# A change to a kernel

A Trainium2 kernel in raw Bass. Each change is traced through the code before it is run; then its result is given, and at the end why.

## The inputs

From the reference program:

~~~python
D_MODEL = 2048
BATCH = 1
SEQ = 512
DEPTH = 1
DEC_BATCH = 8
DEC_SEQ = 1
PAST_LEN = 1024
PAGE_SIZE = 128
HEAD_DIM = 64
N_HEADS = (D_MODEL // 2) // HEAD_DIM
N_KV = N_HEADS // 4
Q_PER_KV = N_HEADS // N_KV
ATTN_W = N_HEADS * HEAD_DIM
KV_W = 2 * N_KV * HEAD_DIM
CMP_BLOCK = 32
CMP_STRIDE = 16
CMP_R = CMP_BLOCK // CMP_STRIDE
CMP_HIDDEN = 2 * HEAD_DIM
SEL_BLOCK = 64
SEL_TOPN = 16
WINDOW = 512
SEL_Q_BLOCK = 64
WIN_Q_BLOCK = 128
SELECT_FORCE = 1.0e4
ATTN_SCALE = HEAD_DIM ** -0.5
D_INNER = D_MODEL // 2
SSM_HEAD_DIM = 64
N_SSM_HEADS = D_INNER // SSM_HEAD_DIM
N_SSM_GROUPS = 2
SSM_HEADS_PER_GROUP = N_SSM_HEADS // N_SSM_GROUPS
D_STATE = 128
CONV_W = 4
CONV_DIM = D_INNER + 2 * N_SSM_GROUPS * D_STATE
SSD_CHUNK = 256
MIX_W = ATTN_W + D_INNER
D_FF = 4 * D_MODEL
IN_SPLITS = (ATTN_W, KV_W, KV_W, KV_W, 3 * N_HEADS, D_INNER, CONV_DIM, N_SSM_HEADS)
IN_COLS = sum(IN_SPLITS)
NORM_EPS = 1e-5
kernel_name = 'nsa_ssd_parallel_hybrid_step'
~~~

The reference program's inputs, by name, type and shape:

~~~text
x_prompt: float32 [1, 512, 2048]
x_sample: float32 [8, 1, 2048]
cache_kv_cmp: float32 [1, 80, 128, 2, 4, 64]
cache_kv_sel: float32 [1, 80, 128, 2, 4, 64]
state_kv_win: float32 [1, 8, 512, 2, 4, 64]
state_conv: float32 [1, 8, 3, 1536]
state_ssm: float32 [1, 8, 16, 64, 128]
page_table: int32 [8, 8]
ln_mix: float32 [1, 2048]
w_in: float32 [1, 2048, 5184]
cmp_pe: float32 [1, 2, 32, 64]
cmp_w1: float32 [1, 2, 32, 64, 128]
cmp_b1: float32 [1, 2, 128]
cmp_w2: float32 [1, 2, 128, 64]
cmp_b2: float32 [1, 2, 64]
conv_w: float32 [1, 4, 1536]
conv_b: float32 [1, 1536]
dt_bias: float32 [1, 16]
a_log: float32 [1, 16]
d_skip: float32 [1, 16]
ssm_norm: float32 [1, 1024]
w_out: float32 [1, 2048, 2048]
ln_mlp: float32 [1, 2048]
w_up: float32 [1, 2048, 8192]
w_down: float32 [1, 8192, 2048]
ln_final: float32 [2048]
~~~

## The kernel

This version passes the check below. Parts that the changes do not touch are left out, as marked.

~~~python
from contextlib import ExitStack
import concourse.bass as bass
from concourse import mybir
F32 = mybir.dt.float32
F32R = mybir.dt.float32r
I32 = mybir.dt.int32
U32 = mybir.dt.uint32
ALU = mybir.AluOpType
ACT = mybir.ActivationFunctionType
AX = mybir.AxisListType
P = 128
D_MODEL = 2048
SEQ = 512
NB = 8
NT = SEQ + NB
HN = NT // 2
KT = D_MODEL // P
# ... lines 18 to 21 left out
HD = 64
# ... lines 23 to 26 left out
CHID = 2 * HD
# ... lines 28 to 36 left out
DFF = 4 * D_MODEL
# ... lines 38 to 44 left out
PK, PN = 4, 256
# ... lines 46 to 48 left out
IN_PIECES = IN_BLOCKS * (KT // PK)
GD_PIECES = KT // PK
OUT_BLOCKS = D_MODEL // PN
OUT_PIECES = OUT_BLOCKS * (MIX // P // PK)
FC = 1024
N_CHUNK = DFF // FC
UP_BLOCKS, DOWN_BLOCKS = FC // PN, D_MODEL // PN
UP_PIECES, DOWN_PIECES = UP_BLOCKS * (KT // PK), DOWN_BLOCKS * (FC // P // PK)
CHUNK_PIECES = UP_PIECES + DOWN_PIECES
OUT0 = IN_PIECES + GD_PIECES
MLP0 = OUT0 + OUT_PIECES
R_LNMIX, R_LNMLP, R_LNFIN, R_SSMN, R_CB, R_CW, R_B1, R_B2K = 0, 16, 32, 48, 56, 68, 116, 118
class Chain:
    def __init__(self, eng, sem):
        self.eng, self.sem, self.n = eng, sem, 0
    def step(self, ins):
        self.n += 1
        ins.then_inc(self.sem, 1)
        return ins
    def settle(self):
        self.eng.wait_ge(self.sem, self.n)
class Part:
    def __init__(self, sem, base):
        self.sem, self.base = sem, base
    def __call__(self, n):
        return self.sem, n + self.base
def build_program(nc, i, o):
    with ExitStack() as ctx:
        def sem(name):
            return ctx.enter_context(nc.semaphore(name))
        def series(name, *parts):
            shared, base_ = sem(name), 0
# ... lines 81 to 88 stand in the diff
        p_half, p_silu = series("p_act_done", ("p_half", 2), ("p_silu", 2))
        a_gate, a_mask = series("a_act_done", ("a_gate", 2), ("a_mask", 2))
        n_q, nc_max, nc_p, nc_Tc, n_imp1, n_drop = series("n_dve_first", ("n_q", 1), ("nc_max", 1), ("nc_p", 2), ("nc_Tc", 2), ("n_imp1", 1), ("n_drop", 1))
        nc_s, nc_T, n_imp = series("n_pe_first", ("nc_s", 1), ("nc_T", 1), ("n_imp", 2))
        n_max, n_pd = series("n_dve_last", ("n_max", 2), ("n_pd", 3))
        n_oc, n_o, n_mix = series("n_dve_end", ("n_oc", 4), ("n_o", 2), ("n_mix", 8))
        d_u, d_ln, e_dd, d_xa, f_z, d_te, d_btok = series("d_act_done", ("d_u", 1), ("d_ln", 2), ("e_dd", 1), ("d_xa", 12), ("f_z", 8), ("d_te", 2), ("d_btok", 2))
        d_xp, d_e, d_acs, d_diag, d_conv, d_dta, d_ae, d_xdt, d_cbm = series("d_dve_done", ("d_xp", 1), ("d_e", 2), ("d_acs", 4), ("d_diag", 4), ("d_conv", 12), ("d_dta", 1), ("d_ae", 1), ("d_xdt", 8), ("d_cbm", 2))
        d_ct, d_T, d_xT, d_bT, d_cb, d_st = series("d_pe_done", ("d_ct", 1), ("d_T", 2), ("d_xT", 8), ("d_bT", 2), ("d_cb", 2), ("d_st", 8))
        f_so, f_sq, f_rms = series("f_act_done", ("f_so", 2), ("f_sq", 8), ("f_rms", 2))
        f_T, f_sum = series("f_pe_done", ("f_T", 2), ("f_sum", 8))
        f_g, f_mix = series("f_dve_done", ("f_g", 8), ("f_mix", 8))
        arena = ctx.enter_context(nc.sbuf_tensor("arena", [P, 53200], F32))
        base = nc.sbuf_base - 53200 * 4
        limit = 53200 * 4
        def at(name, shape, off, dt=F32):
            n = 4
            for s in shape[1:]:
                n *= s
            assert off + n <= limit, (name, off + n, limit)
            return nc.alloc_sbuf_tensor_at(name, shape, dt, offset=base + off)
        TILE = NT * 4
        M_CONST, M_RING = 0, 12288
        M_RAW, M_HI, M_LO = M_RING, M_RING + 16384, M_RING + 24576
        M0 = M_RING + 32768
        A0, A1, A2, A3, A4 = (M0 + n * KT * TILE for n in range(5))
        MF = A2 + NTILE * TILE
        ident = at("ident", [P, P], 0)
        ones = at("ones", [P, P], 512)
        pcol = at("pcol", [P, P], 1024)
        rstd_bc = at("rstd_bc", [P, 2, HN], 1536)
        small = at("small", [P, 64], 1536 + TILE)
        idx_c = at("idx_c", [P, 4], 3872, U32)
        idx_s = at("idx_s", [P, NB], 3904, U32)
        kc_T = at("kc_T", [P, 2, NB, 64], 4096)
        kcp_T = at("kcp_T", [P, 2, 32], 8192)
        bias1 = at("bias1", [P, 2], 8448)
        w_raw = at("w_raw", [P, N_RAW, PK, PN], M_RAW)
        w_hi = at("w_hi", [P, N_SPLIT, PK, PN], M_HI, F32R)
        w_lo = at("w_lo", [P, N_SPLIT, PK, PN], M_LO, F32R)
        h_hi = at("h_hi", [P, KT, NT], A0, F32R)
        h_lo = at("h_lo", [P, KT, NT], A1, F32R)
        proj = at("proj", [P, NTILE, 2, HN], A2)
        pt = proj[:].rearrange("p t h n -> p t (h n)")
        vc = at("vc", [64, NB, 256], MF)
# ... lines 134 to 143 stand in the diff
        block = ctx.enter_context(nc.Block())
        cmask = at("cmask", [P, P], 8704)
        causT = at("causT", [P, P], 9216)
        b2v_bc = at("b2v_bc", [P, HD], 9728)
        cmpmask = at("cmpmask", [P, 4, 32], 9984)
        same_grp = at("same_grp", [P, P], 10496)
        sel_mat = at("sel_mat", [64, 17], 11008)
        own_batch = at("own_batch", [P, NB], 11104)
        dskip = at("dskip", [P, 8], 11136)
        hpar = at("hpar", [P, 4], 11168)
        blk_no = at("blk_no", [P, 17], 11200)
        valid0 = at("valid0", [P, 1], 11296)
        eps_col = at("eps_col", [P, 1], 11328)
        blk_i = at("blk_i", [P, 17], 11360, I32)
        pidx = at("pidx", [P, 4], 11456, I32)
        ptab_c = at("ptab_c", [P, 4], 11488, I32)
        ptab_s = at("ptab_s", [P, NB], 11520, I32)
        sel_m2 = at("sel_m2", [64, 17], 11552)
        prow = at("prow", [P, P], MF + 9984)
        pe_row = at("pe_row", [32, P], MF + 10496)
        peT = at("peT", [P, 32], MF + 11008)
        w2 = at("w2", [P, 2, HD], MF + 11136)
        small_ld, pool_c, pe_par, par_c = sem("small_ld"), sem("pool_c"), sem("pe_par"), sem("par_c")
        dve_ch, act_ch, pool_ch = sem("dve_ch"), sem("act_ch"), sem("pool_ch")
        w1_ld, tab_ld, idx_rdy = sem("w1_ld"), sem("tab_ld"), sem("idx_rdy")
        SMALL_LOADS = []
        def rows(src, lo, n):
            SMALL_LOADS.append((prow[lo:lo + n, :], src))
# ... lines 172 to 190 left out
        def const_sp(e):
# ... lines 192 to 199 left out
            for dst, src in SMALL_LOADS:
                e.dma_start(dst, src, allow_slow_non_contiguous=True).then_inc(small_ld, 16)
            e.wait_ge(seg_ld, 16)
            e.dma_start(w1[:].rearrange("p c r j f -> p c (r j) f"),
                        i["cmp_w1"].rearrange("a c (l j) d f -> (a j d) c l f", j=2)).then_inc(w1_ld, 16)
        def const_pool(e, ch):
# ... lines 206 to 211 left out
            ch.step(e.memset(ident[:], 0.0))
            keep(ident[:], ALU.not_equal, 1.0, 0, 1, [[-1, P]])
            ch.settle()
            e.memset(ones[:], 1.0).then_inc(pool_c, 1)
        def const2_pool(e, ch):
# ... lines 217 to 220 left out
            for tile, v in ((cmask, 0.0), (causT, 1.0), (cmpmask, 0.0), (same_grp, 1.0), (sel_mat, 1.0),
                            (sel_m2, 1.0), (own_batch, 1.0), (valid0, 1.0), (small, 1.0), (eps_col, EPS)):
# ... lines 223 to 254 left out
            ch.step(e.tensor_copy(pcol[:], PS[:, 0, 0:P]))
            e.tensor_copy(peT[:], PS[:, 1, 0:32]).then_inc(par_c, 1)
            ch.settle()
        def bias_dve(e):
            e.wait_ge(pe_par, 3)
            e.tensor_tensor(bias1[:], PS[:, 4, 0:2], pcol[:, R_B1:R_B1 + 2], ALU.add).then_inc(par_c, 1)
        def const_pe(e):
            e.wait_ge(pool_c, 2)
            e.wait_ge(small_ld, 16 * N_SMALL)
            e.transpose(PS[:, 0, 0:P], prow[:], ident[:]).then_inc(pe_par, 1)
            e.transpose(PS[:, 1, 0:32], pe_row[:], ident[0:32, 0:32]).then_inc(pe_par, 1)
        def bias_pe(e):
            e.wait_ge(w1_ld, 16)
            for c in range(2):
                for l in range(16):
                    last = e.matmul(PS[:, 4, c:c + 1], w1[:, c, l // 8, l % 8, :], peT[:, c * 16 + l:c * 16 + l + 1],
                                    start=(l == 0), stop=(l == 15))
            last.then_inc(pe_par, 1)
        N_ST = 4
        seg_ld, c_order = sem("seg_ld"), sem("c_order")
        c_turned, c_ev_act, c_ev_dve = sem("c_turned"), sem("c_ev_act"), sem("c_ev_dve")
        c_prod, c_half, c_sum, c_silu, c_w2, c_kout, c_vout = (
# ... lines 277 to 283 stand in the diff
            for t in range(N_ST):
                if t == 0:
                    e.wait_ge(idx_rdy, 4)
                else:
                    e.wait_ge(c_order, 8 * t)
                e.indirect_dma_start(
                    out=seg_raw[:].rearrange("p j c d -> p (j c d)"), out_offset=None, in_=rows_c,
                    in_offset=bass.IndirectOffsetOnAxis(ap=idx_c[:, t:t + 1], axis=0)).then_inc(seg_ld, 16)
        def compress_pe(e):
            e.wait_ge(par_c, 1)
            def turn(t):
                for cg in range(8):
                    e.wait_ge(c_order, 8 * t + cg + 1)
                    for h in range(2):
                        f = (t * 8 + cg) * 2 + h
                        if f >= 4:
                            e.wait_ge((c_ev_act, c_ev_dve)[h], f // 2 - 1)
                        for x in range(4):
                            j = 2 * (4 * h + x)
                            last = e.transpose(PS[:, f % 4, x * P:x * P + P],
                                               seg_ord[:, cg, j:j + 2, :].rearrange("p j d -> p (j d)"), ident[:])
                        last.then_inc(c_turned, 1)
            def products(t):
                e.wait_ge(c_ev_act, 8 * (t + 1))
                e.wait_ge(c_ev_dve, 8 * (t + 1))
                for r in (1, 0):
                    for c in range(2):
# ... lines 311 to 314 left out
                        for j in range(8):
                            last = e.matmul(PS[:, 4 + 2 * c + r, :], w1[:, c, r, j, :],
                                            segT[:, t % 2, 4 * c:4 * c + 4, j, :],
                                            start=(j == 0), stop=(j == 7))
                        last.then_inc(c_prod, 1)
# ... lines 320 to 334 left out
            for t in range(N_ST):
                if t + 1 < N_ST:
# ... lines 337 to 342 left out
            second_layer(N_ST - 1)
        def turned_copy(t, h, copy, done, e):
            if t >= 2:
                e.wait_ge(c_prod, 4 * (t - 1))
            for cg in range(8):
                f = (t * 8 + cg) * 2 + h
                e.wait_ge(c_turned, f + 1)
                copy(segT[:, t % 2, cg, 4 * h:4 * h + 4, :],
                     PS[:, f % 4, :].rearrange("p (j s) -> p j s", j=4)).then_inc(done, 1)
        def compress_act(e):
            copy = lambda out, in_: e.activation(out, in_, ACT.Copy)
            turned_copy(0, 0, copy, c_ev_act, e)
            for t in range(N_ST):
                if t + 1 < N_ST:
                    turned_copy(t + 1, 0, copy, c_ev_act, e)
                for c in range(2):
                    e.wait_ge(c_prod, 4 * t + c + 1)
# ... lines 360 to 363 left out
                for c in range(2):
# ... lines 365 to 367 left out
                    e.activation(hid_s[:, c, :, 0:NCMP_S], hid[:, c, :, 0:NCMP_S], ACT.Silu,
                                 bias=bias1[:, c:c + 1]).then_inc(c_silu, 1)
        def compress_dve(e):
# ... lines 371 to 388 left out
                    e.tensor_copy(seg_ord[:, cg], seg_raw[:, :, cg, :]).then_inc(c_order, 1)
            order(0)
            turned_copy(0, 1, copy, c_ev_dve, e)
            bias_dve(e)
            for t in range(N_ST):
                if t + 1 < N_ST:
                    order(t + 1)
                    turned_copy(t + 1, 1, copy, c_ev_dve, e)
                if t:
                    outputs(t - 1)
                for c in range(2):
                    e.wait_ge(c_prod, 4 * t + 3 + c)
                    e.wait_ge(c_half, 2 * t + 1 + c)
                    if t:
                        e.wait_ge(c_silu, 2 * t)
                    e.tensor_tensor(hid[:, c, :, 0:NCMP_S],
                                    PS[:, 4 + 2 * c, :].rearrange("p (g n) -> p g n", n=64)[:, :, 0:NCMP_S],
                                    second[:, c, :, 1:64], ALU.add).then_inc(c_sum, 1)
            outputs(N_ST - 1)
        x_ld = sem("x_ld")
        xs_ld = [sem(f"xs_ld{n}") for n in range(5)]
        diag = at("diag", [P, 4, P], A2 + 49152)
# ... lines 411 to 446 stand in the diff
                e.scalar_tensor_tensor(out=h_lo[:, k, :], in0=psf[:, s * 512:s * 512 + NT],
# ... lines 448 to 453 stand in the diff
            for t in range(5):
                e.wait_ge(xs_ld[t], 16)
            for k in range(KT):
                s = 2 * (k % 3)
                if k >= 3:
                    e.wait_ge(*x_lo(k - 2))
                for t in range(4):
# ... lines 461 to 466 stand in the diff
        w_land = [sem(f"w_land{n}") for n in range(N_RAW)]
        win_out = sem("win_out")
        w_hi_rdy, w_lo_rdy, w_used = sem("w_hi_rdy"), sem("w_lo_rdy"), sem("w_used")
        g_out = sem("g_out")
        def load_piece(e, n, n0, parts, first=False):
            if not first:
                e.wait_ge(w_lo_rdy, n - N_RAW + 1)
            assert len(parts) == 2
            for dst, src in parts:
                e.dma_start(dst, src).then_inc(w_land[n0 % N_RAW], 16)
        def split_views(n0, paired):
            hi, lo, raw = w_hi[:, n0 % N_SPLIT], w_lo[:, n0 % N_SPLIT], w_raw[:, n0 % N_RAW]
            if not paired:
                return [(hi, lo, raw)]
            place = lambda w: w.rearrange("p k (m a d) -> p k m a d", m=2, a=2)
            return [(place(hi)[:, :, :, a, :], place(lo)[:, :, :, a, :],
                     raw[:, :, a * P:a * P + P].rearrange("p k (m d) -> p k m d", m=2)) for a in range(2)]
        def hi_piece(e, n, n0, uses, first=False, paired=False):
            e.wait_ge(w_land[n0 % N_RAW], 32 * uses)
            if not first:
                e.wait_ge(w_used, n - N_SPLIT + 1)
            for a, (hi, _, raw) in enumerate(split_views(n0, paired)):
# ... lines 489 to 495 left out
        def mul_piece(e, n, n0, bank, hi, lo, k0, first, last, tiles=2):
            e.wait_ge(w_lo_rdy, n + 1)
            s = n0 % N_SPLIT
            for k in range(PK):
                for m in range(tiles):
                    st, sp = first and k == 0, last and k == PK - 1
# ... lines 502 to 511 left out
        def proj_sp(e):
            wq = w_in[:, 0:1024].rearrange("(k p) (gp a r n) -> p k gp a r n", p=P, gp=2, a=2, r=2)
            n = 0
            for blk in range(4):
                for kp in range(4):
                    s = n % N_RAW
                    if n % 2:
                        b = n // 2
                        e.dma_start(o["kv_win_s"][0, b, 0:WIN - 1], i["state_kv_win"][0, b, 1:WIN]).then_inc(win_out, 16)
                    load_piece(e, n, n, [
                        (w_raw[:, s, :, a * P:a * P + P],
                         wq[:, kp * PK:kp * PK + PK, blk // 2, a, blk % 2]) for a in range(2)], first=n < N_RAW)
                    n += 1
            def regular(n, blocks, col0):
                with e.Fori(0, blocks // 2) as it:
                    for z in range(8):
                        s = z % N_RAW
                        col = it * (2 * PN) + (col0 + (z // 4) * PN)
                        src = pair_src(w_in, (z % 4) * PK, bass.ds(col, PN))
                        load_piece(e, it * 8 + (n + z), z, [
                            (w_raw[:, s, 2 * y:2 * y + 2, :], src[y]) for y in range(2)])
            regular(16, 6, C_KV)
            regular(16 + 24, 10, C_Z)
            for kp in range(4):
                n = IN_PIECES + kp
                rows_k = slice(kp * PK * P, (kp + 1) * PK * P)
                load_piece(e, n, n, [
# ... lines 539 to 547 stand in the diff
            hi_piece(e, IN_PIECES + 2, 2, IN_PIECES // 4 + 1)
# ... lines 549 to 558 stand in the diff
            with e.Fori(Q_PIECES // 8, IN_BLOCKS // 2) as it:
                for z in range(2, 10):
                    lo_piece(e, it * 8 + z, z)
                    if z in (5, 9):
                        for m in range(2):
                            proj_out(e, it * 4 + (2 * (z // 8) + m), 4 * (z // 8) + 2 * m)
            lo_piece(e, IN_PIECES + 2, 2)
            lo_piece(e, IN_PIECES + 3, 3)
# ... lines 567 to 578 stand in the diff
                    e.wait_ge(g_out, it * 4 + (2 * half - 2))
                    block(it * 8 + 4 * half, 4 * half, 4 * half)
            e.wait_ge(g_out, 2 * IN_BLOCKS - 2)
            for kp in range(GD_PIECES):
                n = IN_PIECES + kp
                mul_piece(e, n, n, 0, h_hi, h_lo, kp * PK, kp == 0, kp == 3, tiles=1)
        kv_tok = at("kv_tok", [P, 4, 3 * KVW], A1)
        kvs_tok = at("kvs_tok", [NB, 3 * KVW], A1 + 24576)
        xl_tok = at("xl_tok", [3 + NB, CONV_DIM], M_HI)
        cmp_rows_out = sem("cmp_rows_out")
        r_turned, r_act, r_dve, q_scaled, rows_out = (
            sem(n) for n in ("r_turned", "r_act", "r_dve", "q_scaled", "rows_out"))
        R_FILLS = []
        for c in range(3):
            for t in range(4):
                R_FILLS.append((kv_tok[:, t, c * KVW:(c + 1) * KVW], P,
                                [pt[:, T_KC + 4 * c + x, t * P:t * P + P] for x in range(4)]))
        for c in range(3):
            R_FILLS.append((kvs_tok[:, c * KVW:(c + 1) * KVW], NB,
                            [pt[:, T_KC + 4 * c + x, SEQ:NT] for x in range(4)]))
        for c in range(3):
            R_FILLS.append((xl_tok[:, c * 512:(c + 1) * 512], 3 + NB,
                            [pt[:, T_X + 4 * c + x, SEQ - 3:NT] for x in range(4)]))
        def rows_pe(e):
            e.wait_ge(g_out, NTILE)
            for f, (_, n, srcs) in enumerate(R_FILLS):
                if f >= 8:
                    e.wait_ge((r_act, r_dve)[f % 2], f // 2 - 3)
                for x, src in enumerate(srcs):
                    last = e.transpose(PS[0:n, f % 8, x * P:x * P + P], src, ident[:])
# ... lines 609 to 639 left out
        segp = at("segp", [32, STRIDE, 8, HD], A0)
        segp_ord = at("segp_ord", [32, 8, STRIDE, HD], M_RING)
        w1p = at("w1p", [P, 2, 16, CHID], A0)
        segp_T = at("segp_T", [P, 8, 8, 32], A2 + T_KC * TILE)
# ... lines 644 to 664 left out
        def cmp_p_pe(e):
            e.wait_ge(*p_order(1))
            for cg in range(8):
                if cg >= 4:
                    e.wait_ge(*p_ev(cg - 3))
                for j in range(8):
                    last = e.transpose(PS[:, cg % 4, j * 32:j * 32 + 32],
                                       segp_ord[:, cg, 2 * j:2 * j + 2, :].rearrange("p j d -> p (j d)"),
                                       ident[0:32, 0:32])
# ... lines 674 to 692 left out
        def cmp_p_act(e):
# ... lines 694 to 697 left out
            for c in range(2):
                e.wait_ge(*p_sum(c + 1))
                e.activation(hidp_s[:, c, :, 0:NCMP_P], hid_p[:, c, :, 0:NCMP_P], ACT.Silu,
                             bias=bias1[:, c:c + 1]).then_inc(p_silu.sem, 1)
# ... lines 702 to 723 left out
        mixf = at("mixf", [P, KT, NT], A0)
# ... lines 725 to 730 left out
        prob = at("prob", [P, 2, 2, SEQ], A0)
        probT = at("probT", [P, 2, 2, SEQ], A0 + 8192)
        o_sc = at("o_sc", [P, 2, 8, HD], A0 + 16384)
        pc = [at(f"pc{x}", [P, 16, 32], (A0 + 20480, A0)[x]) for x in range(2)]
        pc_e = [at(f"pc_e{x}", [P, 16, 32], (A0 + 22528, A0 + 2048)[x]) for x in range(2)]
        pcT = at("pcT", [P, 4, P], A0 + 24576)
        vbd = at("vbd", [P, NKV, 4, HD], A0 + 26624)
# ... lines 738 to 754 left out
        def gate_pe(e):
# ... lines 756 to 758 left out
            for qt in range(4):
                e.transpose(PS[:, 0, qt * 48:qt * 48 + 48], pt[0:48, T_GD, qt * P:qt * P + P], ident[0:48, 0:48])
            e.transpose(PS[0:NB, 0, 192:240], pt[0:48, T_GD, SEQ:NT], ident[0:48, 0:48]).then_inc(a_gT, 1)
        def gate_act(e):
# ... lines 763 to 766 left out
            e.activation(id_r[:], ident[:], ACT.Copy).then_inc(a_mask.sem, 1)
        def att_cmp_pe(e):
# ... lines 769 to 780 left out
            for g in range(NKV):
# ... lines 782 to 784 left out
                for r in range(4):
                    last = e.transpose(PS[:, 1, r * P:r * P + P],
                                       pc_e[g % 2][:, 4 * r:4 * r + 4, :].rearrange("p t n -> p (t n)"), ident[:])
# ... lines 788 to 797 left out
        def att_cmp_dve(e, ch):
# ... lines 799 to 810 left out
            def normed(g):
# ... lines 812 to 815 left out
                ch.step(e.reciprocal(rc, dn))
# ... lines 817 to 853 left out
        def att_pe(e):
# ... lines 855 to 866 left out
            def turn(u):
# ... lines 868 to 872 left out
                for b in range(2):
                    for k in range(qt + 1):
                        last = e.transpose(PS[:, 4 + b, k * P:k * P + P], prob[:, u % 2, b, k * P:k * P + P], ident[:])
# ... lines 876 to 897 left out
        def att_act(e):
            for u in range(NU):
# ... lines 900 to 906 left out
                for b in range(2):
                    e.wait_ge(as_max, 2 * u + b + 1)
                    e.activation(prob[:, u % 2, b, 0:w], PS[:, 2 * (u % 2) + b, 0:w], ACT.Exp,
                                 bias=negmax[:, h % 2, 2 * qt + b:2 * qt + b + 1],
                                 accum_out=den[:, h % 2, 2 * qt + b:2 * qt + b + 1]).then_inc(as_exp, 1)
# ... lines 912 to 920 left out
        def att_dve(e, ch):
# ... lines 922 to 931 left out
            def head_out(h):
                e.wait_ge(as_exp, 8 * (h + 1))
                ch.step(e.reciprocal(rec[:, h % 2], den[:, h % 2]))
# ... lines 935 to 957 left out
        def att_pool(e):
            e.wait_ge(ac_done, NKV)
            for h in range(NH):
                e.wait_ge(as_out, h + 1)
                dst = att[:, :, h * HD:h * HD + HD]
                for b in range(2):
                    if b:
                        e.wait_ge(att_add, 2 * h + 1)
                    src = o_sc[:, h % 2].rearrange("p (t b) d -> p t b d", b=2)[:, :, b, :]
                    e.tensor_tensor(dst, dst, src, ALU.add).then_inc(att_rdy if (h, b) == (NH - 1, 1) else att_add, 1)
# ... lines 968 to 970 left out
        def att_mix_pe(e):
            e.wait_ge(att_rdy, 1)
            for t in range(8):
                if t >= 4:
                    e.wait_ge(m_out, t - 3)
                for qt in range(4):
                    last = e.transpose(PS[:, MIX_BANK[t % 4], qt * P:qt * P + P], att[:, qt, t * P:t * P + P], ident[:])
# ... lines 978 to 985 left out
        sel_x = at("sel_x", [P, 8, KVW], A2)
        SEL = (sel_t[:, 0], sel_t[:, 1], sel_x[:])
        o_t = at("o_t", [NH, NB, 256], A2 + 16384)
        win_t = at("win_t", [P, NS, 4, 256], A1)
        qz = at("qz", [P, 2, NB, P], A2 + T_KC * TILE)
        kT_s = at("kT_s", [P, 2, 2, 1024], A2)
        kT_w = at("kT_w", [P, 2, 2, SEQ], A1 + 16384)
        pr_s = at("pr_s", [P, 1032], A2 + 24576)
        pr_w = at("pr_w", [P, SEQ], A2 + 28736)
        pT_s = at("pT_s", [P, 8, P], A2 + 30784)
        pT_w = at("pT_w", [P, 4, P], A2 + 34880)
        diag_n = at("diag_n", [P, P], A2 + 36928)
        o_s = at("o_s", [P, P], A2 + 37440)
        swapm = at("swapm", [P, P], A2 + 37952)
        pnz = at("pnz", [NB, P], A2 + 38464)
# ... lines 1001 to 1074 left out
        def smp_pe(e):
            e.wait_ge(m_out, 8)
            e.wait_ge(*nc_p(2))
            e.transpose(PS[0:NCMP_S, 5, 0:P], pn[:, 0:NCMP_S], ident[:])
            e.transpose(PS[0:NCMP_S, 5, P:2 * P], pg[:, 0:NCMP_S], ident[:]).then_inc(nc_T.sem, 1)
# ... lines 1080 to 1085 left out
            for k in range(12):
                last = e.transpose(PS[:, 2, P + 24 * k:P + 24 * k + 24], cst[:, k * P:k * P + P], ident[0:24, 0:24])
            last.then_inc(d_ct.sem, 1)
            def fill(b):
# ... lines 1090 to 1092 left out
                for x in range(6):
# ... lines 1094 to 1096 left out
                    for y in range(4):
                        if x < 4:
                            src = sel_t[:, s, 4 * (x % 2) + y, (x // 2) * P:(x // 2) * P + P]
                        else:
                            src = win_t[:, sw, y, (x - 4) * P:(x - 4) * P + P]
                        last = e.transpose(PS[:, 5 + f % 3, y * P:y * P + P], src, ident[:])
# ... lines 1103 to 1121 left out
            for y in range(8):
                e.transpose(PS[:, 5 + y // 4, (y % 4) * P:(y % 4) * P + P], pr_s[:, y * P:y * P + P], ident[:])
            for y in range(4):
                e.transpose(PS[:, 7, y * P:y * P + P], pr_w[:, y * P:y * P + P], ident[:])
# ... lines 1126 to 1141 left out
            for gp in range(2):
                for b in range(NB):
                    last = e.transpose(PS[:, 4 + gp, b * NH:b * NH + NH], o_t[:, b, gp * P:gp * P + P], ident[0:NH, 0:NH])
# ... lines 1145 to 1158 left out
        def smp_cmp_act(e):
            e.wait_ge(*nc_max(1))
            e.activation(pn[:, 0:NCMP_S], PS[:, 3, 0:NCMP_S], ACT.Exp, bias=smax[:, 0:1],
                         accum_out=sden[:, 0:1]).then_inc(nc_exp, 1)
        def smp_act(e):
# ... lines 1164 to 1166 left out
            e.activation(pr_w[:], PS[:, 4, :], ACT.Exp, bias=smax[:, 2:3], accum_out=sden[:, 2:3]).then_inc(n_exp, 1)
            e.wait_ge(*n_max(2))
            e.activation(pr_s[:, 0:1025], pr_s[:, 0:1025], ACT.Exp, bias=smax[:, 1:2],
                         accum_out=sden[:, 1:2]).then_inc(n_exp, 1)
            e.wait_ge(n_pT, 1)
            e.activation(pT_s[:].rearrange("p y n -> p (y n)"), psf[:, 5 * 512:7 * 512], ACT.Copy).then_inc(n_pTc, 1)
        def q_dve(e, ch):
# ... lines 1174 to 1185 left out
            e.tensor_copy(swapm[:, 0:HD], ident[:, HD:P])
            e.tensor_copy(swapm[:, HD:P], ident[:, 0:HD]).then_inc(n_q.sem, 1)
        def smp_dve(e, ch):
# ... lines 1189 to 1191 left out
            ch.step(e.reciprocal(srec[:, 0:1], sden[:, 0:1]))
# ... lines 1193 to 1229 left out
            ch.step(e.reciprocal(srec[:, 1:3], sden[:, 1:3]))
# ... lines 1231 to 1236 left out
            e.tensor_scalar(diag_n[:], ident[:], pr_s[:, 1024:1025], None, ALU.mult).then_inc(n_pd.sem, 1)
# ... lines 1238 to 1252 left out
            for half in range(2):
                for a in range(2):
                    src = (o_s[:] if a == half else PS[:, 1, 0:P])[half * HD:half * HD + HD, :]
                    for gp in range(2):
                        c0 = 8 * gp + 4 * a + half
                        e.tensor_copy(
                            mixf[half * HD:half * HD + HD, 4 * gp + 2 * a:4 * gp + 2 * a + 2, SEQ:NT],
                            src.rearrange("p (b h) -> p h b", h=NH)[:, c0:c0 + 3:2, :]).then_inc(n_mix.sem, 1)
# ... lines 1261 to 1263 left out
        c_tmp = at("c_tmp", [P, 2, NT], A0 + 8 * TILE)
        xdt = at("xdt", [P, NC, DI], A2 + 24960)
        st = at("st", [P, NC, DI], M_RING)
        cst = at("cst", [3 * NB, CONV_DIM], A0 + 8 * TILE)
# ... lines 1268 to 1283 left out
        sp = [at(f"sp{n}", [P, NT], A0 + 8 * TILE + 6144 + TILE * n) for n in range(5)]
        XR = A2 + 16384
# ... lines 1286 to 1295 left out
        ssm_rms = at("ssm_rms", [P, 2, NT], A2 + (T_X + 8) * TILE)
# ... lines 1297 to 1363 left out
        def dt_dve(e, ch):
# ... lines 1365 to 1376 left out
            ch.step(e.reciprocal(ex, u))
# ... lines 1378 to 1395 left out
            for c in range(NC):
                e.tensor_scalar(diag_e[R, c, :], ident[R, R], acs[R, c * P + P - 1:c * P + P], None,
# ... lines 1398 to 1486 left out
        def ssd_prep_act(e, b):
# ... lines 1488 to 1496 left out
            if b:
                for k in CONV_AT[b]:
                    e.wait_ge(*d_conv(k + 1))
                    e.activation(xa[:, k, :], c_tmp[:, k % 2, :], ACT.Silu,
                                 bias=pcol[:, R_CB + k:R_CB + k + 1]).then_inc(d_xa.sem, 1)
# ... lines 1502 to 1520 left out
        def ssd_pe(e):
            e.wait_ge(*n_mix(8))
            e.wait_ge(*d_acs(NC))
            for c in range(NC):
                e.transpose(PS[:, 0, c * 32:c * 32 + 16], pt[R, T_GD, c * P:c * P + P], ident[R, R])
                last = e.transpose(PS[:, 0, c * 32 + 16:c * 32 + 32], acs[R, c * P:c * P + P], ident[R, R])
# ... lines 1527 to 1530 left out
            for f in range(2 * NC):
# ... lines 1532 to 1535 left out
                for x in range(4):
                    last = e.transpose(PS[:, 2 + f % 2, x * P:x * P + P], xa[:, 4 * half + x, c * P:c * P + P], ident[:])
                last.then_inc(d_xT.sem, 1)
            e.wait_ge(*d_xa(12))
            for f in range(2):
                for x in range(4):
                    last = e.transpose(PS[:, 4 + f, x * P:x * P + P],
                                       xa[:, 8 + x % 2, (2 * f + x // 2) * P:(2 * f + x // 2) * P + P], ident[:])
# ... lines 1544 to 1609 left out
        def step_diag(e, b):
            if b:
                e.wait_ge(e_bc, b + 1)
            e.tensor_tensor(diag_b[:], ident[:].unsqueeze(1).to_broadcast([P, 4, P]),
# ... lines 1614 to 1637 left out
        def ssd_end_pe(e):
            e.wait_ge(d_stc, 2 * NC)
            e.wait_ge(h_ebc, NH)
            for k in range(8):
                last = e.transpose(PS[:, k // 4, (k % 4) * P:(k % 4) * P + P], st[:, NC - 1, k * P:k * P + P], ident[:])
# ... lines 1643 to 1656 left out
            turn_x(e, KT)
        sqb = at("sqb", [P, 2, NT], A1)
        def ssd_end_act(e, ch):
# ... lines 1660 to 1663 left out
            for k in range(8):
# ... lines 1665 to 1667 left out
                e.activation(sqb[:, k % 2, :], mixf[:, 8 + k, :], ACT.Square).then_inc(f_sq.sem, 1)
# ... lines 1669 to 1672 left out
            take_x(e, KT)
# ... lines 1674 to 1679 left out
        def norm_rms(e, g):
            e.activation(ssm_rms[:, g].rearrange("p (h n) -> p h n", h=2), PS[:, 4 + 2 * g:6 + 2 * g, 0:HN],
                         ACT.Sqrt, scale=1.0 / (DI // NG), bias=eps_col[:]).then_inc(f_rms.sem, 1)
# ... lines 1683 to 1686 left out
        def normed_groups(e, ch, g):
            e.wait_ge(*f_rms(g + 1))
            ch.step(e.reciprocal(ssm_rms[:, g], ssm_rms[:, g]))
# ... lines 1690 to 1694 left out
        x_r = [at(f"x_r{t}", [P, D_MODEL], off) for t, off in enumerate((A2, A2 + 8192, M_RING + 24576, MF))]
        xs_r = at("xs_r", [4 * NB, D_MODEL // 4], A2 + T_GD * TILE)
        x_acc = at("x_acc", [P, KT, 2, HN], A3)
        xf = x_acc[:].rearrange("p t h n -> p t (h n)")
        mix_hi = at("mix_hi", [P, KT, NT], A1, F32R)
        mix_lo = at("mix_lo", [P, KT, NT], A2, F32R)
        h2_hi = at("h2_hi", [P, KT, NT], A4, F32R)
        h2_lo = at("h2_lo", [P, KT, NT], A0, F32R)
# ... lines 1703 to 1706 left out
        relu = at("relu", [P, 2, 2, HN], A2)
        sqr = at("sqr", [P, 2, NT], A2 + 2 * TILE)
        y_0 = at("y_0", [P, KT, NT], A4)
        y_out = at("y_out", [P, 4, D_MODEL], A0)
        ys_out = at("ys_out", [NB, D_MODEL], A2 + 16384)
# ... lines 1712 to 1716 left out
        G_MLP0 = G_OUT0 + KT
        G_CHUNK = FC // P + KT
# ... lines 1719 to 1726 left out
        def out_sp(e):
            e.wait_ge(*f_T(2))
            for blk in range(OUT_BLOCKS):
                for kp in range(4):
                    n = OUT0 + 4 * blk + kp
                    src = pair_src(w_o, kp * PK, slice(blk * PN, blk * PN + PN))
                    load_piece(e, n, n, [(w_raw[:, n % N_RAW, 2 * y:2 * y + 2, :], src[y]) for y in range(2)])
        def out_pe(e):
            e.wait_ge(r_acc, KT + 1)
            for blk in range(OUT_BLOCKS):
                if blk >= 2:
                    e.wait_ge(g_out, G_OUT0 + 2 * (blk - 1))
                for kp in range(4):
                    n = OUT0 + 4 * blk + kp
                    if blk == 0:
                        e.wait_ge(m_lo, PK * (kp + 1))
                    elif (blk, kp) == (1, 0):
                        e.wait_ge(*f_rms(2))
                    mul_piece(e, n, n, 4 * (blk % 2), mix_hi, mix_lo, kp * PK, kp == 0, kp == 3)
            e.wait_ge(g_out, G_MLP0 - 2)
            e.wait_ge(o_sum, KT)
# ... lines 1748 to 1750 left out
        def out_act(e):
# ... lines 1752 to 1765 left out
            e.activation(rstd_bc[:], PS[:, 0:2, 0:HN], ACT.Sqrt, scale=1.0 / D_MODEL, bias=eps_col[:]).then_inc(o_rms, 1)
        def turn_x(e, k):
            if k >= 4:
                e.wait_ge(r_acc, k - 3)
            if k < KT:
                for t in range(4):
                    last = e.transpose(PS[:, k % 4, t * P:t * P + P], x_r[t][:, k * P:k * P + P], ident[:])
            else:
                for j in range(4):
                    last = e.transpose(PS[:, k % 4, j * 32:j * 32 + 32], xs_r[:, j * P:j * P + P], ident[0:32, 0:32])
            last.then_inc(r_pe, 1)
        def take_x(e, k):
            e.wait_ge(r_pe, k + 1)
            if k < KT:
# ... lines 1780 to 1791 left out
        def normed_act(e, blk):
            for k in (2 * blk, 2 * blk + 1):
                e.wait_ge(g_out, G_OUT0 + k + 1)
                e.activation(h2_hi[:, k, :], xf[:, k, :], ACT.Copy,
                             scale=pcol[:, R_LNMLP + k:R_LNMLP + k + 1]).then_inc(o_hi, 1)
                if k >= 2:
                    e.wait_ge(o_sum, k - 1)
                e.activation(sq2[:, k % 2, :], xf[:, k, :], ACT.Square).then_inc(o_sq, 1)
        def out_dve(e, ch):
# ... lines 1801 to 1806 left out
            for k in range(8, KT):
# ... lines 1808 to 1825 left out
            e.reciprocal(rstd_bc[:], rstd_bc[:]).then_inc(o_rstd, 1)
        def residual(e, tile, bank):
            e.tensor_tensor(x_acc[:, tile], PS[:, bank:bank + 2, 0:HN], x_acc[:, tile], ALU.add).then_inc(g_out, 1)
        def out_pool(e):
            for k in range(KT):
# ... lines 1831 to 1839 left out
        def mlp_sp(e):
            def chunk(c):
                n0 = c * CHUNK_PIECES + MLP0
                with e.Fori(0, UP_BLOCKS // 2) as it:
                    for z in range(8):
                        col = c * FC + it * (2 * PN) + (z // 4) * PN
                        src = pair_src(w_u, (z % 4) * PK, bass.ds(col, PN))
                        load_piece(e, n0 + it * 8 + z, z, [(w_raw[:, z % N_RAW, 2 * y:2 * y + 2, :], src[y])
                                                           for y in range(2)])
                with e.Fori(0, DOWN_BLOCKS // 2) as it:
                    for z in range(4):
                        col = it * (2 * PN) + (z // 2) * PN
                        parts = []
                        for y in range(2):
                            row = c * FC + ((z % 2) * PK + 2 * y) * P
# ... lines 1855 to 1860 left out
        def mlp_pe(e):
            e.wait_ge(o_rms, 1)
            with e.Fori(0, N_CHUNK) as c:
                n0, g0 = c * CHUNK_PIECES + MLP0, c * G_CHUNK + G_MLP0
                with e.Fori(0, UP_BLOCKS // 2) as it:
                    for half in range(2):
                        e.wait_ge(g_out, g0 + it * 4 + (2 * half - 2))
                        for kp in range(4):
                            z = 4 * half + kp
                            e.wait_ge(o_lo, PK * (kp + 1))
                            mul_piece(e, n0 + it * 8 + z, z, 4 * half, h2_hi, h2_lo, kp * PK, kp == 0, kp == 3)
                with e.Fori(0, DOWN_BLOCKS // 2) as it:
                    for half in range(2):
                        e.wait_ge(g_out, g0 + it * 4 + (2 * half - 2 + FC // P))
                        for kp in range(2):
                            z = 2 * half + kp
                            e.wait_ge(g_out, g0 + 4 * (kp + 1))
                            mul_piece(e, n0 + it * 4 + (UP + z), z, 4 * half, u_hi, u_lo, kp * PK, kp == 0, kp == 1)
# ... lines 1879 to 1903 left out
        def squared(e, c, g0, tile, m):
# ... lines 1905 to 1907 left out
            e.activation(sqr[:, m, :], relu[:, m].rearrange("p h n -> p (h n)"), ACT.Square).then_inc(u_sq, 1)
            e.wait_ge(u_sq, count + 1)
            e.activation(u_hi[:, tile, :], sqr[:, m, :], ACT.Copy).then_inc(u_hi_rdy, 1)
        def mlp_dve(e):
            def chunk(c, last):
# ... lines 1913 to 1935 left out
                else:
# ... lines 1937 to 1940 left out
                    for m in range(2):
                        residual(e, KT - 2 + m, 4 + 2 * m)
# ... lines 1943 to 1949 left out
        def final_act(e, blk):
            for k in (2 * blk, 2 * blk + 1):
                e.wait_ge(g_out, G_LAST + k + 1)
                e.wait_ge(o_sum, KT + k - 1)
                e.activation(sq2[:, k % 2, :], xf[:, k, :], ACT.Square).then_inc(o_sq, 1)
                e.activation(y_0[:, k, :], xf[:, k, :], ACT.Copy,
                             scale=pcol[:, R_LNFIN + k:R_LNFIN + k + 1]).then_inc(y_0rdy, 1)
        def final_pool(e):
            e.wait_ge(o_pe, 1)
            for k in range(KT):
                e.wait_ge(o_sq, KT + k + 1)
                if k == 0:
                    e.tensor_copy(ssq_a[:], sq2[:, 0, :]).then_inc(o_sum, 1)
                else:
                    e.wait_ge(o_sum, KT + k)
# ... lines 1965 to 1969 left out
        def final_pe(e):
            e.wait_ge(g_out, G_LAST + KT)
            e.wait_ge(o_sum, 2 * KT)
# ... lines 1973 to 1976 left out
            e.wait_ge(y_0rdy, KT)
            for f, (t, q) in enumerate(Y_FILLS):
# ... lines 1979 to 1981 left out
                for x in range(4):
                    last = e.transpose(PS[0:n, f % 6, x * P:x * P + P], y_0[:, 4 * q + x, y_src(t)], ident[:])
# ... lines 1984 to 1991 left out
        def final_act2(e):
            e.wait_ge(y_rs, 1)
            e.activation(y_rms[:, 0:4], PS[:, 7, 0:4], ACT.Sqrt, scale=1.0 / D_MODEL, bias=eps_col[:]).then_inc(y_col, 1)
            e.activation(y_rms[0:NB, 4:5], PS[0:NB, 7, 4:5], ACT.Sqrt, scale=1.0 / D_MODEL,
                         bias=eps_col[0:NB, :]).then_inc(y_col, 1)
            e.wait_ge(y_ready, 2)
            final_out(e, 0, lambda a, b, s: e.activation(a, b, ACT.Copy, scale=s), y_ev_a)
        y_ready = sem("y_ready")
        def final_dve(e):
            e.wait_ge(y_col, 2)
            e.reciprocal(y_rstd[:, 0:4], y_rms[:, 0:4]).then_inc(y_ready, 1)
            e.reciprocal(y_rstd[0:NB, 4:5], y_rms[0:NB, 4:5]).then_inc(y_ready, 1)
# ... lines 2004 to 2022 left out
            smp_sp(e)
            e.wait_ge(*n_mix(8))
            ssd_sp(e)
            out_sp(e)
            mlp_sp(e)
            final_sp(e)
            e.wait_ge(win_out, 16 * NB)
        @block.gpsimd
        def _(e):
            ch = Chain(e, pool_ch)
            const_pool(e, ch)
            compress_pool(e)
            const2_pool(e, ch)
            values_pool(e)
            q_pool(e)
            att_pool(e)
            smp_pool(e, ch)
            ssd_pool(e, ch)
            out_pool(e)
            final_pool(e)
        @block.scalar
        def _(e):
# ... lines 2045 to 2051 stand in the diff
            att_cmp_act(e)
            att_act(e)
            smp_cmp_act(e)
            att_mix_act(e)
            smp_act(e)
            ssd_act(e, ch)
            ssd_end_act(e, ch)
            out_act(e)
            mlp_act(e)
            final_act2(e)
        @block.vector
        def _(e):
            ch = Chain(e, dve_ch)
# ... lines 2065 to 2071 stand in the diff
            q_dve(e, ch)
            att_dve(e, ch)
            smp_dve(e, ch)
            ssd_dve(e, ch)
            ssd_end_dve(e, ch)
            out_dve(e, ch)
            mlp_dve(e)
            final_dve(e)
        @block.tensor
        def _(e):
            const_pe(e)
            compress_pe(e)
            x_pe(e)
            proj_pe(e)
            rows_pe(e)
            cmp_p_pe(e)
            gate_pe(e)
            att_cmp_pe(e)
            att_pe(e)
            smp_cmp_pe(e)
            att_mix_pe(e)
            smp_pe(e)
            ssd_pe(e)
# ... lines 2095 to 2101 left out
OUTPUTS = {
    "y_prompt": (1, SEQ, D_MODEL), "y_sample": (NB, 1, D_MODEL),
# ... lines 2104 to 2123 left out
~~~

## The check

Each version is built for the chip and then run in the instruction-level simulator with its race detector on. The run must end, and the outputs must be finite and agree with the reference within bounds. A version can fail by a data race, a semaphore race, a deadlock, NaN or inf, wrong values, a read of memory that it has not written, or a refusal by the build. The simulator fills memory that was never written with NaN and refuses most reads of bytes that still belong to an earlier tile.

## Change 1, to the kernel above

~~~diff
--- before.py
+++ after.py
@@ -81,8 +81,8 @@
             for _, count in parts:
                 yield Part(shared, base_)
                 base_ += count
-        x_sq, x_hi, x_rms = series("x_act_done", ("x_sq", 1), ("x_hi", 16), ("x_rms", 1))
-        x_diag, x_lo = series("x_dve_done", ("x_diag", 5), ("x_lo", 16))
+        x_hi, x_sq, x_rms = series("x_act_done", ("x_hi", 16), ("x_sq", 1), ("x_rms", 1))
+        x_lo, x_diag = series("x_dve_done", ("x_lo", 16), ("x_diag", 5))
         x_turned, x_bcd = series("x_pe_done", ("x_turned", 16), ("x_bcd", 1))
         p_turned, p_prod, p_w2 = series("p_pe_done", ("p_turned", 8), ("p_prod", 4), ("p_w2", 2))
         p_order, p_ev, p_sum, p_out = series("p_dve_done", ("p_order", 1), ("p_ev", 8), ("p_sum", 2), ("p_out", 3))
@@ -134,10 +134,10 @@
         vcp = at("vcp", [32, 256], MF + 8192)
         seg_raw = at("seg_raw", [P, STRIDE, 8, HD], A0)
         seg_ord = at("seg_ord", [P, 8, STRIDE, HD], A0 + 32768)
-        segT = at("segT", [P, 2, 8, 8, P], A0 + 65536)
-        w1 = at("w1", [P, 2, 2, 8, CHID], A0 + 131072)
+        segT = at("segT", [P, 2, 8, 8, P], A2)
+        w1 = at("w1", [P, 2, 2, 8, CHID], A2 + 65536)
         xtok = at("xtok", [P, 4, D_MODEL], A2)
-        xs_tok = at("xs_tok", [NB, D_MODEL], A2 + 32768)
+        xs_tok = at("xs_tok", [NB, D_MODEL], M_LO)
         sq_junk = at("sq_junk", [P, D_MODEL], A2 + 40960)
         PS = ctx.enter_context(nc.psum_tensor("PS", [P, 8, 512], F32))
         psf = PS[:].rearrange("p b n -> p (b n)")
@@ -277,7 +277,7 @@
             sem(n) for n in ("c_prod", "c_half", "c_sum", "c_silu", "c_w2", "c_kout", "c_vout"))
         second = at("second", [P, 2, 8, 64], MF + 11648)
         assert MF + 11648 + 4096 <= limit
-        hid = at("hid", [P, 2, 8, 64], A0 + 147456)
+        hid = at("hid", [P, 2, 8, 64], M_HI + 4096)
         hid_s = at("hid_s", [P, 2, 8, 64], M_HI)
         def compress_pool(e):
             rows_c = i["cache_kv_cmp"].rearrange("a n (s j) c g d -> (a n s) (j c g d)", j=STRIDE)
@@ -411,36 +411,31 @@
         diag_s = at("diag_s", [NB, NB], A2 + 51200)
         ssq, rms, rstd = small[:, 0:5], small[:, 8:13], small[:, 16:21]
         def x_sp(e):
-            e.wait_ge(c_prod, 4 * N_ST)
+            e.wait_ge(c_prod, 4 * (N_ST - 1))
             for t in range(4):
                 e.dma_start(xtok[:, t, :], i["x_prompt"][0, t * P:t * P + P, :]).then_inc(xs_ld[t], 16)
             e.dma_start(xs_tok[:], i["x_sample"].rearrange("b t d -> (b t) d")).then_inc(xs_ld[4], 16)
         def x_act(e, ch):
             e.wait_ge(pool_c, 3)
-            for t in range(5):
-                e.wait_ge(xs_ld[t], 16)
-                src = xtok[:, t, :] if t < 4 else xs_tok[:]
-                n = P if t < 4 else NB
-                if t:
-                    ch.settle()
-                ch.step(e.activation(sq_junk[0:n, :], src, ACT.Square, accum_out=ssq[0:n, t:t + 1]))
-            ch.settle()
-            e.activation(rms, ssq, ACT.Sqrt, scale=1.0 / D_MODEL, bias=eps_col[:]).then_inc(x_sq.sem, 1)
             for k in range(KT):
                 e.wait_ge(*x_turned(k + 1))
                 s = 2 * (k % 3)
                 e.activation(h_hi[:, k, :], psf[:, s * 512:s * 512 + NT], ACT.Copy,
                              scale=pcol[:, R_LNMIX + k:R_LNMIX + k + 1]).then_inc(x_hi.sem, 1)
+        def square_sum(e, ch, t):
+            e.wait_ge(xs_ld[t], 16)
+            src = xtok[:, t, :] if t < 4 else xs_tok[:]
+            n = P if t < 4 else NB
+            if t:
+                ch.settle()
+            ch.step(e.activation(sq_junk[0:n, :], src, ACT.Square, accum_out=ssq[0:n, t:t + 1]))
+        def token_rms(e, ch):
+            ch.settle()
+            e.activation(rms, ssq, ACT.Sqrt, scale=1.0 / D_MODEL, bias=eps_col[:]).then_inc(x_sq.sem, 1)
             e.wait_ge(*x_bcd(1))
             rf = rstd_bc[:].rearrange("p h n -> p (h n)")
             e.activation(rf, psf[:, 6 * 512:6 * 512 + NT], ACT.Copy).then_inc(x_rms.sem, 1)
         def x_dve(e, ch):
-            e.wait_ge(*x_sq(1))
-            ch.step(e.reciprocal(rstd, rms))
-            ch.settle()
-            for t in range(4):
-                e.tensor_scalar(diag[:, t, :], ident[:], rstd[:, t:t + 1], None, ALU.mult).then_inc(x_diag.sem, 1)
-            e.tensor_scalar(diag_s[:], ident[0:NB, 0:NB], rstd[0:NB, 4:5], None, ALU.mult).then_inc(x_diag.sem, 1)
             for k in range(KT):
                 e.wait_ge(*x_hi(k + 1))
                 s = 2 * (k % 3)
@@ -448,6 +443,13 @@
                                        scalar=pcol[:, R_LNMIX + k:R_LNMIX + k + 1],
                                        in1=h_hi[:, k, :].bitcast(F32), op0=ALU.mult,
                                        op1=ALU.subtract).then_inc(x_lo.sem, 1)
+        def rstd_dve(e, ch):
+            e.wait_ge(*x_sq(1))
+            ch.step(e.reciprocal(rstd, rms))
+            ch.settle()
+            for t in range(4):
+                e.tensor_scalar(diag[:, t, :], ident[:], rstd[:, t:t + 1], None, ALU.mult).then_inc(x_diag.sem, 1)
+            e.tensor_scalar(diag_s[:], ident[0:NB, 0:NB], rstd[0:NB, 4:5], None, ALU.mult).then_inc(x_diag.sem, 1)
         def x_pe(e):
             e.wait_ge(c_kout, N_ST)
             e.wait_ge(c_vout, N_ST)
@@ -461,6 +463,7 @@
                     e.transpose(PS[:, s, t * P:t * P + P], xtok[:, t, k * P:k * P + P], ident[:])
                 e.transpose(PS[:, s + 1, 0:NB], xs_tok[:, k * P:k * P + P],
                             ident[0:NB, 0:NB]).then_inc(x_turned.sem, 1)
+        def rstd_pe(e):
             e.wait_ge(*x_diag(5))
             e.matmul(PS[:, 6, :], ones[:], diag[:].rearrange("p t n -> p (t n)"), start=True, stop=True)
             e.matmul(PS[:, 7, 0:NB], ones[0:NB, :], diag_s[:], start=True, stop=True).then_inc(x_bcd.sem, 1)
@@ -539,9 +542,13 @@
                     (w_raw[:, n % N_RAW, :, at_:at_ + w],
                      w_in[rows_k, c:c + w].rearrange("(k p) n -> p k n", p=P))
                     for at_, w, c in ((0, 48, C_GATE), (DT0, NH, C_DT))])
-        def proj_act(e):
+        def proj_act(e, ch):
             for n in range(Q_PIECES + 2):
                 hi_piece(e, n, n, n // N_RAW + 1, first=n < N_SPLIT, paired=n < Q_PIECES)
+                if n < 5:
+                    square_sum(e, ch, n)
+                if n == 4:
+                    token_rms(e, ch)
             with e.Fori(Q_PIECES // 8, IN_BLOCKS // 2) as it:
                 for z in range(2, 10):
                     hi_piece(e, it * 8 + z, z, it * 2 + (z // 4 + 1))
@@ -549,10 +556,12 @@
             hi_piece(e, IN_PIECES + 3, 3, IN_PIECES // 4 + 1)
         def proj_out(e, tile, bank):
             e.tensor_tensor(proj[:, tile], PS[:, bank:bank + 2, 0:HN], rstd_bc[:], ALU.mult).then_inc(g_out, 1)
-        def proj_dve(e):
-            e.wait_ge(*x_rms(1))
+        def proj_dve(e, ch):
             for n in range(Q_PIECES + 2):
                 lo_piece(e, n, n, paired=n < Q_PIECES)
+                if n == 4:
+                    rstd_dve(e, ch)
+                    e.wait_ge(*x_rms(1))
                 if n >= 5 and n % 4 == 1:
                     for m in range(2):
                         proj_out(e, 2 * (n // 4 - 1) + m, 4 * ((n // 4 - 1) % 2) + 2 * m)
@@ -567,12 +576,13 @@
             e.wait_ge(w_used, IN_PIECES + GD_PIECES)
             proj_out(e, T_GD, 0)
         def proj_pe(e):
-            e.wait_ge(*x_lo(KT))
-            e.wait_ge(*x_rms(1))
             def block(n, n0, bank):
                 for kp in range(4):
+                    e.wait_ge(*x_lo(PK * (kp + 1)))
                     mul_piece(e, n + kp, n0 + kp, bank, h_hi, h_lo, kp * PK, kp == 0, kp == 3)
             block(0, 0, 0)
+            rstd_pe(e)
+            e.wait_ge(*x_rms(1))
             block(4, 4, 4)
             with e.Fori(1, IN_BLOCKS // 2) as it:
                 for half in range(2):
@@ -2045,7 +2055,7 @@
             ch = Chain(e, act_ch)
             compress_act(e)
             x_act(e, ch)
-            proj_act(e)
+            proj_act(e, ch)
             rows_act(e)
             cmp_p_act(e)
             gate_act(e)
@@ -2065,7 +2075,7 @@
             const_dve(e, ch)
             compress_dve(e)
             x_dve(e, ch)
-            proj_dve(e)
+            proj_dve(e, ch)
             rows_dve(e)
             cmp_p_dve(e)
             att_cmp_dve(e, ch)
~~~

### Trace

1. The diff, hunk by hunk.
 - Series: `x_hi` takes base 0 and `x_sq` base 16; `x_lo` takes base 0 and `x_diag` base 16.
 - Placement: `segT` moves to A2, `w1` to A2 + 65536, `xs_tok` to M_LO, and `hid` to M_HI + 4096.
 - `x_sp` waits for `c_prod` 12 instead of 16.
 - `x_act` and `x_dve` lose the statistics. These become `square_sum`, `token_rms` and `rstd_dve`; `rstd_pe` is split off from `x_pe`.
 - `proj_act` runs `square_sum(n)` after hi pieces 0 to 4 and `token_rms` after piece 4.
 - `proj_dve` runs `rstd_dve` and the `x_rms` wait after lo piece 4.
 - `proj_pe` waits for `x_lo` per k group, and runs `rstd_pe` after block 0.
 - Two callers now pass `ch`.

2. Semaphore bases. On ACT, x_hi gives 1 to 16, x_sq 17, x_rms 18. The issue order is x_act, then token_rms's Sqrt, then its Copy after `x_bcd`. On DVE, x_lo gives 1 to 16 and the five diag writes give 17 to 21, with `rstd_dve` after `x_dve`. The bases match the new order on both queues.

3. Addresses. TILE = 2080 and KT*TILE = 33280. M_RAW = 12288, M_HI = 28672, M_LO = 36864, A0 = 45056, A1 = 78336, A2 = 111616. `segT` takes 2*8*8*128*4 = 65536 bytes, 111616 to 177152. `w1` takes 16384, to 193536. NTILE is set in unprinted lines; the pieces give 20 blocks of two tiles plus the gate tile, 41, so MF = 196896 and `w1` ends below it. `seg_ord` ends at 110592, below A2. `hid` is 4096 bytes, 32768 to 36864, between `hid_s` and M_LO. These placements are disjoint.

4. Does the earlier `xtok` load overwrite live `segT`? `xtok` is 32768 bytes, 111616 to 144384, exactly `segT[:, 0]`. Products are counted four per t, so 12 means t = 0, 1 and 2 have completed. Step t = 3 uses `segT[:, t % 2]` = half 1, from 144384. No later turn writes half 0. `e.wait_ge(c_prod, 4 * (N_ST - 1))` closes this.

5. `sq_junk` starts at A2 + 40960 = 152576, inside `segT[:, 1]`. Its first write is in `proj_act`, after ACT has seen `x_turned` 16. PE reaches x_pe only after `c_kout` and `c_vout` N_ST, behind products(3). `diag` at A2 + 49152 is written later still. The second half is dead by then.

6. `xs_tok` is [8, 2048] fp32, 8192 bytes per partition on partitions 0 to 7, 36864 to 45056. `w_lo` starts at the same M_LO. One slot is PK*PN*4 = 4096 bytes; the 8192 between M_HI and M_LO, and between M_LO and M0, fit N_SPLIT = 2. So slot 0 covers 36864 to 40960 and slot 1 covers 40960 to 45056, on all partitions. Who reads `xs_tok`, and when does `lo_piece` write `w_lo`?

7. First reader: x_pe's transposes. DVE finishes x_dve, behind x_hi(16) and x_turned(16), before `lo_piece(e, 0, 0, ...)`. The transposes are safe.

8. Second reader: `square_sum(e, ch, 4)`, `src = xtok[:, t, :] if t < 4 else xs_tok[:]`. It is placed after hi_piece(4) on ACT. By hand:
 - hi pieces 0 and 1 carry no `w_used` wait.
 - hi_piece(2) waits `w_used` 1, which needs PE to finish mul_piece(0). That waits `w_lo_rdy` 1, so lo_piece(0) has already written slot 0.
 - hi_piece(3) waits `w_used` 2, so lo_piece(1) has written slot 1.
 - hi_piece(4) waits `w_used` 3, so lo_piece(2) has rewritten slot 0.
 The body of lo_piece is left out. The signature of `mul_piece` and its `w_lo_rdy` wait, with the `split_views` hi/lo pairing, show that it produces the `w_lo` slot which PE reads.
 So before the fifth square sum starts, all 8192 bytes of the sample tokens have been replaced by weight remainders on partitions 0 to 7. `e.wait_ge(xs_ld[t], 16)` orders only the DMA.

9. Is the remaining overlap ordered? lo_piece(3) writes slot 1 once hi piece 3 is ready; nothing makes ACT's square_sum(4) follow it, since hi_piece(4) needs only three used pieces. lo_piece(4) writes slot 0 after hi_piece(4), which ACT issues directly before square_sum(4). In `proj_dve` the only wait upon the statistics is in `rstd_dve` (`x_sq`), and it stands after lo_piece(4). Nothing in the printed loop makes lo_piece(4) wait for square_sum(4), and square_sum(4) waits only on `xs_ld[4]` and its own chain. The Trainium skill's architecture page says engines run in parallel and synchronise only through semaphores, so the DVE write of bytes 36864 to 40960 and the ACT read of the same bytes are concurrent. This is a real race on the same partitions, in addition to the certain overwrite.

10. Can the new order hang first? ACT: hi 0 to 4, square sums, x_sq, then a wait for x_bcd. DVE: lo 0 to 4, then x_sq, reciprocal, diag, then x_rms. PE: block(0) needs lo pieces 0 to 3, then rstd_pe needs diag, then x_rms. Each wait leads to work already reachable; hi_piece(5) comes after x_rms, and block(4)'s piece 4 needs only lo 4. There is no cycle.

11. `square_sum` for t < 4 reads `xtok`, which proj tile 0 would overwrite at A2. `proj_out` first runs at n = 5, after the `x_rms` wait, so those reads are complete. Block(0) writes banks 0 to 3 and the broadcast banks 6 and 7; block(4) starts at bank 4 after the x_rms wait. These hold.

12. Early `x_lo` waits in `proj_pe`: kp 0 to 3 wait 4, 8, 12 and 16. Block(0)'s banks 0 to 3 also hold x turn outputs, but lo_piece(0) follows all sixteen x_lo on DVE, so mul_piece(0) cannot start earlier. The operands and space raise no build objection.

13. Weighing. The fault is `xs_tok` sharing M_LO with `w_lo` while its square sum was moved past lo pieces 0 to 4. The overwrite would also make the sample statistics wrong. The unordered pair, lo_piece(4) against square_sum(4), with lo_piece(3) as a second, is absent any ordering on every schedule and is met in the run itself. The forecast is a data race on SBUF at M_LO.

Verdict before the run: it fails with a data race (chance of passing: 4 in 100).

### Result

The version failed with a data race.

~~~text
RaceCondition: Single-core race (core 0)
READ(xs_tok_72) without proper synchronization with prior op WRITE(w_lo_61) which is DVE instruction #124, but this READ is only synchronized with DVE instructions through #123.
Prior Instruction I-3456 : DVE TensorTensor wait:S[w_hi_rdy]>=4 out=[dt.float32r@w_lo_61_set+1024:[[2048, 128], [128, 8], [1, 64]]] in=[dt.float32@w_raw_59_set+3072:[[4096, 128], [256, 4], [1, 128]], dt.float32@w_hi_60_set+1024:[[2048, 128], [128, 8], [1, 64]]] op=AluOpType.subtract 
Current Instruction I-1571 : ACT Activation wait:S[act_ch]>=4 out=[dt.float32@sq_junk_73_set:[[2048, 8], [1, 2048]], dt.float32@small_53_set+4:[[64, 8], [1, 1]]] in=[dt.float32@xs_tok_72_set:[[2048, 8], [1, 2048]], 0, 1, 0] func=ActivationFunctionType.Square  update:S[act_ch]++1
~~~

## Trying a fix

Steps 8 and 9 found it. The write of `w_lo` at +1024, with `w_raw` at +3072 and `w_hi_rdy` 4, is lo_piece(3) in slot 1; the read waiting for `act_ch` 4 is square_sum(4). `xs_tok` needs bytes outside the ring and a load after their last reader.

~~~diff
--- before.py
+++ after.py
@@ -138,5 +138,5 @@
         w1 = at("w1", [P, 2, 2, 8, CHID], A2 + 65536)
         xtok = at("xtok", [P, 4, D_MODEL], A2)
-        xs_tok = at("xs_tok", [NB, D_MODEL], M_LO)
+        xs_tok = at("xs_tok", [NB, D_MODEL], A2 + 32768)
         sq_junk = at("sq_junk", [P, D_MODEL], A2 + 40960)
         PS = ctx.enter_context(nc.psum_tensor("PS", [P, 8, 512], F32))
@@ -415,4 +415,5 @@
             for t in range(4):
                 e.dma_start(xtok[:, t, :], i["x_prompt"][0, t * P:t * P + P, :]).then_inc(xs_ld[t], 16)
+            e.wait_ge(c_prod, 4 * N_ST)
             e.dma_start(xs_tok[:], i["x_sample"].rearrange("b t d -> (b t) d")).then_inc(xs_ld[4], 16)
         def x_act(e, ch):
~~~

`xs_tok` then covers 144384 to 152576, between `xtok` and `sq_junk`, clear of both weight rings. It overlays `segT` half 1, whose last reads end at `c_prod` 16, a count that PE reaches without SP. Projection writes there follow `x_rms`, hence square_sum(4). The four large loads keep the early wait. The remaining risk is another fault in the reordered statistics or moved tiles that this race hid; none shows in the printed lines. Chance of passing: 88 in 100.

The patched version passed the check.

The pass confirms the repair in the simulator; it was not run on a chip. It cures the fault: `xs_tok` shares no bytes with `w_lo`. It gives up the sample load's early start. "`xs_tok` needs bytes outside the ring" is too strong: a fifth square sum finished before lo_piece(0) would also do. "a count that PE reaches without SP" is false: the products read `w1`, which const_sp loads.

## Why change 1 failed

A wait orders only the work that its count covers and the work ordered before that, and hi_piece(4)'s wait for `w_used` 3 stops at lo_piece(2). The rule comes from the message, and agrees with the skill pages: engines order each other only through semaphores. In the first kernel `e.wait_ge(*x_rms(1))` stood before the first lo piece. A chip would be harmed (not run): pieces 0 to 2 have overwritten the sample tokens before the sum, so the sample rstd is wrong.

The trace in hindsight. Steps 8 and 9 decided it. Step 13 put the pair "lo_piece(4) against square_sum(4)" first, "with lo_piece(3) as a second"; the message names lo_piece(3). Step 9 says "the only wait upon the statistics is in `rstd_dve`"; `e.wait_ge(*x_rms(1))` is another, also after lo_piece(4), so the conclusion stands. The message's row of 2048 elements confirms the two `w_lo` slots that step 6 inferred, and its subtract into `w_lo` what step 8 inferred of lo_piece. The sum MF = 196896 in step 3 rests on an unprinted NTILE.

To carry over. When a change moves a buffer onto bytes that another tile uses, or delays one of its readers, list every reader of the buffer and check that each is ordered before the first later write to the bytes it reads, by what the semaphore waits, or an explicit drain, actually cover.
